# A change to a kernel

A Trainium2 kernel in raw Bass. Each change is traced through the code before it is run; then its result is given, and at the end why.

## The inputs

From the reference program:

~~~python
D_MODEL = 1024
BATCH = 1
SEQ = 256
DEPTH = 2
CHUNK = 64
Q_BLOCK = 128
ROPE_THETA = 10000.0
EPS = 1e-6
A_HEADS = 4
A_HEAD_DIM = 64
A_V_DIM = 2 * A_HEAD_DIM
B_HEADS = 8
B_KV_HEADS = 2
B_HEAD_DIM = 64
WINDOW = 128
WINDOW_CHUNKS = WINDOW // CHUNK
A_Q = A_HEADS * 2 * A_HEAD_DIM
A_K = A_HEADS * 2 * A_HEAD_DIM
A_V = A_HEADS * A_V_DIM
B_Q = B_HEADS * B_HEAD_DIM
B_K = B_KV_HEADS * B_HEAD_DIM
B_V = B_KV_HEADS * B_HEAD_DIM
L0_IN = A_Q + A_K + A_V + B_Q + B_K + B_V
L0_OUT = A_V + B_Q
L0_SPLIT = (A_Q, A_Q + A_K, A_Q + A_K + A_V, A_Q + A_K + A_V + B_Q,
            A_Q + A_K + A_V + B_Q + B_K)
C_HEADS = 16
C_Q_RANK = 256
C_KV_RANK = 128
C_NOPE = 64
C_ROPE = 32
C_V = 64
C_QK = C_NOPE + C_ROPE
C_IN = C_Q_RANK + C_KV_RANK + C_ROPE
C_OUT = C_HEADS * C_V
D_FF = 2816
N_EXPERTS = 8
TOP_K = 2
D_FF_EXPERT = 3584
kernel_name = "hybrid_diff_swa_mla_moe_trunk"
_drawn_inputs = setup_inputs
def setup_inputs(seed: int = 0) -> dict:
    key = jax.random.key(seed)
    ks = jax.random.split(key, 32)
    def w(k, shape, fan_in):
        return jax.random.normal(k, shape, jnp.float32) * fan_in ** -0.5
    def gain(k, n):
        return 1.0 + 0.05 * jax.random.normal(k, (n,), jnp.float32)
    return {
        "x": jax.random.normal(ks[0], (BATCH, SEQ, D_MODEL), jnp.float32),
        "l0_norm_attn": gain(ks[1], D_MODEL),
        "l0_w_in": w(ks[2], (D_MODEL, L0_IN), D_MODEL),
        "l0_a_q_norm": gain(ks[3], A_HEAD_DIM),
        "l0_a_k_norm": gain(ks[4], A_HEAD_DIM),
        "l0_a_lambda": 0.1 * jax.random.normal(ks[5], (4, A_HEAD_DIM), jnp.float32),
        "l0_a_subln": gain(ks[6], A_V_DIM),
        "l0_b_q_norm": gain(ks[7], B_HEAD_DIM),
        "l0_b_k_norm": gain(ks[8], B_HEAD_DIM),
        "l0_b_sinks": 0.5 * jax.random.normal(ks[9], (B_HEADS,), jnp.float32),
        "l0_w_out": w(ks[10], (L0_OUT, D_MODEL), L0_OUT),
        "l0_norm_ffn": gain(ks[11], D_MODEL),
        "l0_ffn_w_gu": w(ks[12], (D_MODEL, 2 * D_FF), D_MODEL),
        "l0_ffn_w_down": w(ks[13], (D_FF, D_MODEL), D_FF),
        "l1_norm_attn": gain(ks[14], D_MODEL),
        "l1_c_w_in": w(ks[15], (D_MODEL, C_IN), D_MODEL),
        "l1_c_q_lora_norm": gain(ks[16], C_Q_RANK),
        "l1_c_kv_lora_norm": gain(ks[17], C_KV_RANK),
        "l1_c_w_uq": w(ks[18], (C_Q_RANK, C_HEADS * C_QK), C_Q_RANK),
        "l1_c_w_ukv": w(ks[19], (C_KV_RANK, C_HEADS * (C_NOPE + C_V)), C_KV_RANK),
        "l1_c_q_norm": gain(ks[20], C_QK),
        "l1_c_k_norm": gain(ks[21], C_QK),
        "l1_c_w_out": w(ks[22], (C_OUT, D_MODEL), C_OUT),
        "l1_norm_ffn": gain(ks[23], D_MODEL),
        "l1_router": w(ks[24], (D_MODEL, N_EXPERTS), D_MODEL),
        "l1_exp_w_gu": w(ks[25], (N_EXPERTS, D_MODEL, 2 * D_FF_EXPERT), D_MODEL),
        "l1_exp_w_down": w(ks[26], (N_EXPERTS, D_FF_EXPERT, D_MODEL), D_FF_EXPERT),
    }
def setup_inputs(seed=0):
    import zlib
    import numpy as np
    out = dict(_drawn_inputs(seed))
    spreads = {}
    factors = {'l0_b_q_norm': 4.691,
     'l0_b_k_norm': 4.711,
     'l0_b_sinks': 8.0,
     'l1_c_q_lora_norm': 3.955,
     'l1_c_kv_lora_norm': 3.08,
     'l1_c_q_norm': 8.0,
     'l1_c_k_norm': 4.146}
    for name, (base, spread) in spreads.items():
        noise = np.random.default_rng([zlib.crc32(name.encode()), seed]).standard_normal(out[name].shape)
        drawn = base * np.exp(spread * noise) if base else spread * noise
        out[name] = __import__('jax').numpy.asarray(drawn.astype(out[name].dtype))
    for name, factor in factors.items():
        out[name] = (out[name] * factor).astype(out[name].dtype)
    return out
~~~

## The kernel

This version passes the check below. Parts that the changes do not touch are left out, as marked.

~~~python
import math
import numpy as np
import concourse.bass as bass
from concourse import mybir
from contextlib import ExitStack
P = 128
D = 1024
SEQ = 256
NT = SEQ // P
KC = D // P
CHUNK = 64
EPS = 1e-6
# ... lines 13 to 26 left out
COLS = 512
# ... lines 28 to 48 left out
def ffn_pieces():
# ... lines 50 to 52 left out
    for k, w in chunks:
        step = PIECE // w
        for kind in ("ffn_g", "ffn_u"):
            out += [(kind, k, c, c + step, w) for c in range(0, KC, step)]
# ... lines 57 to 85 left out
GROUPS_AT = (3, 2, 3, 3, 2, 3, 3, 2)
# ... lines 87 to 89 left out
assert min(GROUPS_AT[0], NG) * GROUP + (PASSES - 1) * CAP >= SEQ
assert SEQ * 2 // 5 <= 64 + (PASSES - 1) * CAP
# ... lines 92 to 118 left out
def gather_of(i):
    return max(i0 for i0 in GATHERS if i0 <= i)
def groups_before(p, i):
    if p == 0:
        return sum(GROUPS_AT[:i])
    return sum(GROUPS_AT) + NG * (NE * (p - 1) + i)
GU_BANKS = ((0, 1, 2), (6, 0, 1), (0, 1, 2), (0, 1, 2))
GU_BANKS0 = ((0, 1, 2), (6, 7, 0), (0, 1, 2), (0, 1, 2))
def bank_user(banks, k, g, ng):
    uses = [(kk, gg) for kk in range(k) for gg in range(ng) if banks[kk][gg] == banks[k][g]]
    return uses[-1] if uses else None
def scatters_before(p, i):
    if p == 0:
        return 4 * sum(at < i for at in SCATTER_AT) + (4 if i > NE else 0)
# ... lines 133 to 139 stand in the diff
SLAB = 1152
HI_AHEAD = (3, 4, 6)
LO_AHEAD = (5, 6)
U0 = len(STREAM)
SLAB_HOMES = 15
FREE_HOME = SLAB_HOMES + LATE_HOMES
EARLY_HOME = FREE_HOME + FREE_HOMES
RESIDUAL_HOME = EARLY_HOME + len(EARLY)
def ring_slot(u):
    return (u + 1) % RING
LAST_RING = [max(u for u in range(U0) if ring_slot(u) == k) for k in range(RING)]
LAST_SPLIT = [max(u for u in range(U0) if u % SLOTS == k) for k in range(SLOTS)]
RING_PAIRS = sorted(range(0, RING, 2), key=lambda k: LAST_RING[k])
SPLIT_PAIRS = sorted(range(SLOTS), key=lambda k: LAST_SPLIT[k])
# ... lines 154 to 225 left out
def build(nc, A):
# ... lines 227 to 229 left out
    with ctx:
        def sb(name, shape, dt=f32):
            return ctx.enter_context(nc.sbuf_tensor(name, shape, dt))
        def sem(name):
            return ctx.enter_context(nc.semaphore(name))
        sb("slab", [P, 15 * PIECE])
        arena = sb("arena", [P, 17696])
# ... lines 237 to 244 left out
        x = sb("x_res", [P, NT, D])
        h = sb("h_tok", [P, NT, D])
        hT_hi = placed("hT_hi", [P, KC, SEQ], f32r, 12)
        hT_lo = placed("hT_lo", [P, KC, SEQ], f32r, 13)
        aT_hi = placed("aT_hi", [P, 4, SEQ], f32r, 14)
        aT_lo = placed("aT_lo", [P, 4, SEQ], f32r, 14.5)
        ident = sb("ident", [P, P])
        stat = sb("stat", [P, sum(R_COLS)])
        neg_half = sb("neg_half", [P, 26])
        misc = arena[:, 17184:17440]
        subln = misc[:, 0:A_VD]
        rw = misc[:, 128:192].rearrange("p (c e) -> p c e", c=KC)
        q_scale = misc[:, 192:256].rearrange("p (k t n) -> p k t n", k=2, t=NT)
        rw_gained = arena[:, 17440:17696].rearrange("p (c n) -> p c n", c=KC)
        slot_gates = sb("slot_gates", [P, SPLIT_BLOCKS])
        rinv = sb("rinv", [P, NT, 16])
        lam = sb("lam", [P, 8])
        gains = sb("gains", [P, N_GAINS + 2 * B_HEADS])
        sinks = gains[:, N_GAINS:].rearrange("p (k n) -> p k n", k=2)
        ffn_scale = sb("ffn_scale", [P, NT, 2])
        nmax = sb("nmax", [1, 1])
        nmax_i = sb("nmax_i", [1, 1], i32)
# ... lines 267 to 273 stand in the diff
        arena1 = arena[:, 1312:6432]
        arena2 = arena[:, 6432:14624]
        arena3 = arena[:, 14624:17184]
        def home(k):
            if k < SLAB_HOMES:
                return homes[:, k, :]
            if k >= FREE_HOME:
                return free_homes[:, k - FREE_HOME, :]
            o = 2048 + (k - SLAB_HOMES) * PIECE
            return arena2[:, o:o + PIECE]
        def quarter(k, j):
            if k < EARLY_HOME:
                return home(k)[:, j * COLS:(j + 1) * COLS]
            if k == RESIDUAL_HOME:
# ... lines 288 to 308 left out
        qkT0 = arena2[:, 0:13 * SEQ].rearrange("p (s n) -> p s n", s=13)
        qT1 = arena2[:, 0:16 * SEQ].rearrange("p (s n) -> p s n", s=16)
        kT1 = arena2[:, 16 * SEQ:32 * SEQ].rearrange("p (s n) -> p s n", s=16)
        z1 = arena2[:, 16 * SEQ:16 * SEQ + NT * C_IN].rearrange("p (t n) -> p t n", t=NT)
        x_cols = arena3[:, 0:KC * SEQ].rearrange("p (c n) -> p c n", c=KC)
        logits_T = arena3[:, 2048:2048 + SEQ]
        idle = arena2[:, 0:COLS]
        onehot = home(SLAB_HOMES)[:, 0:NT * NE * CAP].rearrange("p (t e s) -> p t e s", t=NT, e=NE)
        scatT_all = home(SLAB_HOMES + 2).rearrange("p (e n) -> p e n", e=NE)
        scatT = arena[:, 17440:17696]
        packed = arena[:, 4128:4128 + NT * SLOT0[NE]].rearrange("p (t s) -> p t s", t=NT)
        last_gated = arena[:, 8288:8416].rearrange("p (t s) -> p t s", t=NT)
        scat_blocks = [rounded(f"scat{b}", 256, o) for b, o in enumerate((1024, 17184, 3872, 16928, 17440))]
        y_exp = arena[:, 7264:8288]
        y_blocks = (y_exp, arena[:, 5472:6496])
        act_exp = arena3[:, 1536:2304].rearrange("p (g n) -> p g n", g=NG)
        gate = arena3[:, 0:1536].rearrange("p (g n) -> p g n", g=NG)
        last_weights = (triu, ones)
        raw_gains = arena3[:, D:D + 4 * HD].rearrange("p (k d) -> p k d", k=4)
        raw_lam = arena3[:, D + 256:D + 512].rearrange("p (k d) -> p k d", k=4)
        raw_gains1 = tabs[:, 512:704].rearrange("p (k d) -> p k d", k=2)
        sq = arena3[:, 0:1024]
# ... lines 331 to 336 stand in the diff
        hflat = h[:, :, :].rearrange("p t n -> p (t n)")
        rope_tmp = hflat[:, 1536:2048]
        q1 = (hflat[:, 0:1536], arena3[:, 1024:2560])
        tab0 = tabs[:, 0:1024].rearrange("p (k t c d) -> p k t c d", k=4, t=NT, c=2)
        tab1 = tabs[:, 0:512].rearrange("p (k t c) -> p k t c", k=2, t=NT)
        PS = ctx.enter_context(nc.psum_tensor("PS", [P, 8, COLS], f32))
        def bank(b):
            return PS[:, b, :]
        x_loaded = [sem(f"x_loaded{t}") for t in range(NT)]
        gains_loaded = sem("gains_loaded")
        idle_set = sem("idle_set")
        ident_loaded = sem("ident_loaded")
        early_loaded = sem("early_loaded")
        tab_in = sem("tab_in")
# ... lines 351 to 381 left out
        qkT_ready = sem("qkT_ready")
        scored = sem("scored")
        first_tile = sem("first_tile_done")
        qkT_copied = sem("qkT_copied")
# ... lines 386 to 392 left out
        exp_done = sem("exp_done")
        probs_summed = sem("probs_summed")
        probs_ready = sem("probs_ready")
        probs_transposed = sem("probs_transposed")
# ... lines 397 to 435 left out
        def per(value, e, step):
            return value if e is None else e * step + value
# ... lines 438 to 441 left out
        def _(sp):
# ... lines 443 to 467 left out
            def load_tables():
                sp.dma_start(arena3[:, D:D + 8 * HD], A["head_gains0"].partition_broadcast(P)).then_inc(tab_in, 16)
                sp.dma_start(arena[:, 0:288], A["rope"]).then_inc(tab_in, 16)
                sp.dma_start(misc[:, 0:192], A["subln_router"]).then_inc(early_loaded, 16)
# ... lines 472 to 478 left out
            for u, piece in enumerate(STREAM):
# ... lines 480 to 483 left out
                elif u == first(FFN) + RING:
                    sp.wait_ge(pv_done, 16)
                    load_gains1()
            def first_free(k, count):
                if k < RING:
                    sp.wait_ge(lo_ready, 2 * (LAST_RING[k + count - 1] + 1))
                elif k < RING + 2 * SLOTS:
                    sp.wait_ge(used, LAST_SPLIT[(k - RING) // 2] + 1)
                elif k < 14:
                    sp.wait_ge(used, U0)
                elif k == 14:
                    sp.wait_ge(used, first(FFN) + len(FFN))
                elif k < FREE_HOME:
                    sp.wait_ge(scored, 16)
                elif k == RESIDUAL_HOME:
                    sp.wait_ge(routed, 1)
                    sp.wait_ge(h_ready, NT)
                elif k >= EARLY_HOME:
# ... lines 502 to 504 left out
            def main_pass():
                e, at = 0, 0
                freed = [None] * PLACES
                for q, m0, m1 in TRANSFERS:
                    k, count = PLACE_AT[q]
                    tables = k == SLAB_HOMES and freed[q] is None
                    if tables:
                        load_router()
                    if freed[q] is None:
# ... lines 514 to 546 left out
            most = sp.value_load(nmax_i[0:1, 0:1], min_val=0, max_val=SEQ)
# ... lines 548 to 622 left out
        def _(a):
# ... lines 624 to 628 left out
            def split_piece(u, n):
# ... lines 630 to 633 left out
                for half in halves:
                    for o0, o1, g in half:
                        hi, src = w_hi[:, u % SLOTS, o0:o1], ring[:, ring_slot(u), o0:o1]
                        if g is None:
# ... lines 638 to 645 left out
            def after(u, task=None):
                if task is not None:
# ... lines 648 to 652 left out
                a.activation(dst, src, ACT.Copy).then_inc(hi_split, 1)
            def split_half(i, t, g, b):
                split_bank(i, hT_hi[:, 4 * g:4 * g + 4, t * P:(t + 1) * P], bank(b).rearrange("p (c n) -> p c n", c=4))
            def gained_half(t, g, b):
                a.wait_ge(transposed, X_NORM0 + 2 * g + t + 1)
                for c in range(4 * g, 4 * g + 4):
                    ins = a.activation(hT_hi[:, c, t * P:(t + 1) * P], bank(b)[:, (c % 4) * P:(c % 4 + 1) * P], ACT.Copy,
                                       scale=gains[:, c:c + 1])
                ins.then_inc(hi_split, 1)
            def norm_square(r, t, out):
                a.activation(out, x[:, t, :], ACT.Square,
                             accum_out=stat[:, R_OFF[r + t]:R_OFF[r + t] + 1]).then_inc(squared, 1)
            def attention(s0, kind, ahead, i0):
                def exps(i):
# ... lines 667 to 684 stand in the diff
                def copy_probs(j):
                    t, p = j // 8, j % 8
                    nb = (t + 1) * (1 if kind == "AB" and p < 4 else 2)
                    a.wait_ge(probs_transposed, s0 + j + 1)
                    if j >= 2:
                        a.wait_ge(pv_done, s0 + j - 1)
                    a.activation(probsT[:, j % 2, 0:nb, :],
                                 bank(2 + j % 2)[:, 0:nb * P].rearrange("p (b n) -> p b n", b=nb),
                                 ACT.Copy).then_inc(probsT_ready, 1)
                    if kind == "AB" and p == 5:
                        a.wait_ge(pv_done, s0 + 8 * t + 4)
                        for hd in range(A_HEADS):
                            c = R_OFF[R_SUB + t] + hd
# ... lines 698 to 715 left out
            a.dma_start(ident[:, :], A["ident"]).then_inc(ident_loaded, 16)
# ... lines 717 to 733 left out
            for i, (_, n, c0, c1, w) in enumerate(IN0):
                def task():
# ... lines 736 to 752 left out
                    if q == 1:
                        a.wait_ge(lam_exp, 1)
                        a.activation(lam[:, 2:4], lam[:, 0:2], ACT.Exp).then_inc(lam_exp, 1)
# ... lines 756 to 760 left out
            def copy_heads(i, dst, b):
                a.wait_ge(qk_transposed, i + 1)
                a.activation(dst, b, ACT.Copy).then_inc(qkT_ready, 1)
# ... lines 764 to 768 left out
            attention(0, "AB", range(len(IN0) - LATE, len(IN0)), X_MERGE0)
# ... lines 770 to 781 left out
            for i, (name, k, c0, c1, w) in enumerate(FFN):
# ... lines 783 to 790 left out
                def split_act(kk, ww):
                    for t in range(NT):
                        nj = ww // P
                        split_bank(X_FFN + 2 * kk + t, aT_hi[:, 0:nj, t * P:(t + 1) * P],
# ... lines 795 to 802 left out
                elif (name == "ffn_u" and c1 == KC and k == 0) or \
                        (name == "ffn_d" and transposes_act(k, c1)):
                    after(f0 + i, acts)
                elif i + 1 < len(FFN):
# ... lines 807 to 889 left out
            attention(16, "C", [first(UQ) + i for i in range(len(UQ))], X_MERGE1)
# ... lines 891 to 903 left out
            for t in range(NT):
                o = R_OFF[R_NORM3 + t]
                a.activation(rt[:, NE * t:NE * (t + 1)], rt[:, 16 + NE * t:16 + NE * (t + 1)], ACT.Exp,
# ... lines 907 to 952 left out
            def expert(p, i, e, ng, last):
# ... lines 954 to 965 left out
                for k in range(SETS):
                    for g in range(ng):
# ... lines 968 to 970 left out
                        a.activation(gate[0:64, g, :], PS[0:64, gu_banks[k][g], :], ACT.Tanh, scale=0.5)\
# ... lines 972 to 981 left out
                for g in range(ng):
                    set_done(SETS, g, EXP.index(("gu", SETS, KC // 2 - 1)))
                    a.activation(gate[0:64, g, :], PS[64:P, gu_banks[SETS][g], :], ACT.Copy).then_inc(odd_copied, 1)
                for g in range(ng):
                    a.wait_ge(set3_added, per(gb + g + 1, e, NG))
                    a.activation(PS[0:GROUP, gu_banks[SETS][g], :], gate[0:GROUP, g, :], ACT.Tanh, scale=0.5)\
# ... lines 988 to 990 left out
                elif p and not last:
                    copy_tokens_loop(p, i + 1, e)
                for g in range(ng):
# ... lines 994 to 997 left out
                    a.activation(gate[64:P, g, :], PS[64:P, 3 + g, :], ACT.Copy).then_inc(y_odd, 1)
# ... lines 999 to 1002 left out
            most = a.value_load(nmax_i[0:1, 0:1], min_val=0, max_val=SEQ)
# ... lines 1004 to 1011 left out
        def _(v):
# ... lines 1013 to 1017 left out
            def split_part(u, k):
                halves = piece_halves(u)
                v.wait_ge(hi_ready, 2 * u + (k + 1 if len(halves) == 2 else 2))
                for o0, o1, g in halves[k]:
                    lo, src = w_lo[:, u % SLOTS, o0:o1], ring[:, ring_slot(u), o0:o1]
                    hi = w_hi[:, u % SLOTS, o0:o1].bitcast(f32)
                    if g is None:
# ... lines 1025 to 1036 left out
            def after(u, task=None):
                if task is not None:
# ... lines 1039 to 1061 left out
            def rotate(zt, nh, width, lead, half, cos, sin):
                s = zt.rearrange("p (s n) -> p s n", n=width)
                tmp = rope_tmp[:, 0:nh * 2 * half].rearrange("p (s n) -> p s n", n=2 * half)
                link(v.tensor_tensor(tmp[:, :, 0:half], s[:, :, lead + half:lead + 2 * half],
                                     bc(sin[:, 0:half], 1, nh), ALU.mult))
                link(v.tensor_tensor(tmp[:, :, half:2 * half], s[:, :, lead:lead + half],
                                     bc(sin[:, half:2 * half], 1, nh), ALU.mult))
                link(v.tensor_tensor(s, s, bc(cos, 1, nh), ALU.mult))
                return v.tensor_tensor(s[:, :, lead:], s[:, :, lead:], tmp, ALU.add)
            def query_scale(t, c0, r, nh, scale):
                s = stat[:, R_OFF[r]:R_OFF[r] + nh]
                link(v.tensor_scalar(q_scale[:, 0, t, c0:c0 + nh], s, scale, None, ALU.mult))
                link(v.tensor_scalar(q_scale[:, 1, t, c0:c0 + nh], s, -scale, None, ALU.mult))
            def attention(s0, kind, ahead, i0):
# ... lines 1076 to 1084 stand in the diff
                    if kind == "AB" and j >= 2:
                        if t == 1:
                            link(ins)
                            ins = v.memset(sc[CHUNK:P, :, :, 0:CHUNK], NEG)
                        link(ins)
                        link(v.tensor_reduce(fields[:, 0], sc[:, :, :, 0:nk], AX.X, ALU.max))
                        link(v.tensor_tensor(fields[:, 5], fields[:, 0], scale, ALU.mult))
                        link(v.tensor_tensor(fields[:, 1], fields[:, 5], sink_of(1, j), ALU.min))
                        v.tensor_tensor(fields[:, 3], fields[:, 1], sink_of(0, j), ALU.add)\
                            .then_inc(bias_ready, 1)
                    else:
                        link(ins)
                        link(v.tensor_reduce(fields[:, 0], sc[:, :, :, 0:nk], AX.X, ALU.max))
                        v.tensor_tensor(fields[:, 1], fields[:, 0], scale, ALU.mult).then_inc(bias_ready, 1)
                def sink_of(k, j):
                    return sinks[:, k, :].rearrange("p (m s) -> p m s", m=2)[:, :, 2 * j - 4:2 * j - 2]
# ... lines 1101 to 1111 stand in the diff
                    elif j >= 2:
                        link(v.tensor_tensor(fields[:, 2], fields[:, 2], fields[:, 4], ALU.add))
                        link(v.reciprocal(rinv[:, t, 0:8].rearrange("p (m s) -> p m s", m=2)[:, :, 2 * j - 4:2 * j - 2],
                                          fields[:, 2]))
                    else:
                        link(v.reciprocal(sm[:, 24:28], sm[:, 8:12]))
                        v.tensor_scalar(sm[:, 28:30], sm[:, 26:28], lam[:, 4:5], None, ALU.mult)
                        for s in range(2):
                            p0 = probs[:, i % 2, s, 0, 0:nk]
                            ins = v.tensor_scalar(p0, p0, sm[:, 24 + s:25 + s], None, ALU.mult)
                        link(ins)
                        for s in range(2):
                            p0, p1 = probs[:, i % 2, s, 0, 0:nk], probs[:, i % 2, s, 1, 0:nk]
                            v.scalar_tensor_tensor(out=p0, in0=p1, scalar=sm[:, 28 + s:29 + s], in1=p0,
                                                   op0=ALU.mult, op1=ALU.add).then_inc(probs_ready, 1)
                    if kind == "AB" and j == 3:
                        v.wait_ge(squared, 11 + t)
                        mean_square(R_SUB + t, 1.0 / A_VD)
                def final(t, g):
                    v.wait_ge(pv_done, s0 + 8 * t + 4 * g + 4)
                    if kind == "AB" and g:
                        ins = v.tensor_tensor(h[:, t, 512:1024].rearrange("p (s n) -> p s n", n=HD),
                                              bank(5).rearrange("p (s n) -> p s n", n=HD),
                                              bc(rinv[:, t, 0:8], 2, HD), ALU.mult)
                    elif kind == "AB":
                        o = R_OFF[R_SUB + t]
                        v.wait_ge(rstd_ready, R_SUB + t + 1)
                        ha = h[:, t, 0:512].rearrange("p (s n) -> p s n", n=A_VD)
                        link(v.tensor_tensor(ha, bank(4).rearrange("p (s n) -> p s n", n=A_VD),
                                             bc(stat[:, o:o + 4], 2, A_VD), ALU.mult))
                        ins = v.tensor_tensor(ha, ha, bc(subln[:, :], 1, A_HEADS), ALU.mult)
                    else:
                        ins = v.tensor_tensor(h[:, t, g * 512:(g + 1) * 512].rearrange("p (s n) -> p s n", n=C_V),
                                              bank(4 + g).rearrange("p (s n) -> p s n", n=C_V),
                                              bc(rinv[:, t, 8 * g:8 * g + 8], 2, C_V), ALU.mult)
# ... lines 1147 to 1155 stand in the diff
                    if j == 6:
                        split_half(i0 + 1, 0, 1, 1)
                    if j in LO_AHEAD:
                        split_ahead(ahead[LO_AHEAD.index(j)])
                    if j % 4 == (2 if kind == "C" else 3):
                        final(j // 4, 0)
                    if j % 4 == 3:
                        final(j // 4, 1)
                split_half(i0 + 2, 1, 0, 4)
                split_half(i0 + 3, 1, 1, 5)
                split_ahead(ahead[2])
            def add_residual(t, n, b):
                xs = x[:, t, n * COLS:(n + 1) * COLS]
                v.tensor_tensor(xs, xs, b, ALU.add).then_inc(x_updated, 1)
            def residual(pieces, k, between):
                u0 = first(pieces)
                v.wait_ge(early_out, 1 if pieces is OUT0 else 2)
# ... lines 1173 to 1175 left out
                between()
# ... lines 1177 to 1240 left out
            def copy_heads(i, dst, b):
                v.wait_ge(qk_transposed, i + 1)
                v.tensor_copy(dst, b).then_inc(qkT_copied, 1)
# ... lines 1244 to 1251 left out
            attention(0, "AB", range(len(IN0) - LATE, len(IN0)), X_MERGE0)
# ... lines 1253 to 1271 left out
            for i, (name, k, c0, c1, w) in enumerate(FFN):
# ... lines 1273 to 1284 left out
                def split_act(kk, ww):
                    nj = ww // P
                    for t in range(NT):
                        s = (slice(None), slice(0, nj), slice(t * P, (t + 1) * P))
                        split_bank(X_FFN + 2 * kk + t, aT_lo[s], aT_hi[s],
# ... lines 1290 to 1294 left out
                elif name == "ffn_u" and c1 == KC:
# ... lines 1296 to 1298 left out
                elif name == "ffn_d" and transposes_act(k, c1):
                    after(f0 + i, acts)
                elif name == "ffn_u" and k == 0:
                    first_gates()
                    split_ahead(f0 + i)
                elif i + 2 < len(FFN):
# ... lines 1305 to 1393 left out
            attention(16, "C", [first(UQ) + i for i in range(len(UQ))], X_MERGE1)
# ... lines 1395 to 1405 left out
            v.tensor_copy(logits_T, bank(4)[:, 0:SEQ]).then_inc(logits_out, 1)
# ... lines 1407 to 1445 left out
            def gates_by_slot():
# ... lines 1447 to 1450 left out
                for r, b0, b1 in ((P, 0, last), (n, last, last + 1)):
                    by_expert = PS[0:r, 7, NE * b0:NE * b1].rearrange("p (b e) -> p b e", e=NE)
# ... lines 1453 to 1521 left out
            def silu_first(gu_banks, k, g):
                for j in range(2):
                    c = slice(256 * j, 256 * (j + 1))
                    ins = v.scalar_tensor_tensor(out=act_exp[64 * j:64 * (j + 1), g, :], in0=gate[0:64, g, c], scalar=1.0,
                                                 in1=PS[0:64, gu_banks[k][g], c], op0=ALU.add, op1=ALU.mult)
                ins.then_inc(half_silu, 1)
            def silu_second(gu_banks, k, g):
                for j in range(2):
                    half, c = act_exp[64 * j:64 * (j + 1), g, :], slice(256 * j, 256 * (j + 1))
                    ins = v.scalar_tensor_tensor(out=half, in0=half, scalar=0.5, in1=PS[64:P, gu_banks[k][g], c],
                                                 op0=ALU.mult, op1=ALU.mult)
                ins.then_inc(act_ready, 1)
            def expert(p, i, e, ng):
# ... lines 1535 to 1565 left out
                for g in range(ng):
                    v.wait_ge(odd_copied, per(gb + g + 1, e, NG))
                    v.tensor_tensor(gate[0:64, g, :], gate[0:64, g, :], PS[0:64, gu_banks[SETS][g], :], ALU.add)\
                        .then_inc(set3_added, 1)
                turned(SETS)
                for g in range(ng + 2):
                    if g < ng:
                        v.wait_ge(gate_ready, per(hb + ng * SETS + g + 1, e, 4 * NG))
                        b = gu_banks[SETS][g]
                        v.scalar_tensor_tensor(out=PS[GROUP:64, b, :], in0=PS[0:GROUP, b, :], scalar=1.0,
                                               in1=gate[0:GROUP, g, :], op0=ALU.add, op1=ALU.mult)\
                            .then_inc(half_silu, 1)
                    if 0 < g <= ng:
                        v.wait_ge(half_silu, per(hb + ng * SETS + g, e, 4 * NG))
                        for j in range(4):
                            c = slice(P * j, P * (j + 1))
                            ins = v.scalar_tensor_tensor(out=act_exp[GROUP * j:GROUP * (j + 1), g - 1, 0:P],
                                                         in0=PS[GROUP:64, gu_banks[SETS][g - 1], c], scalar=0.5,
# ... lines 1584 to 1587 left out
                for n in range(2):
                    for g in range(ng):
# ... lines 1590 to 1593 left out
                        v.tensor_tensor(y_blocks[b % 2][o:o + GROUP, n * COLS:(n + 1) * COLS],
                                        gate[64 + r:64 + r + GROUP, g, :], PS[r:r + GROUP, 3 + g, :], ALU.add)\
# ... lines 1596 to 1602 left out
            most = v.value_load(nmax_i[0:1, 0:1], min_val=0, max_val=SEQ)
# ... lines 1604 to 1620 left out
        def _(pe):
# ... lines 1622 to 1625 left out
            def keep_clock(b, n):
                for _ in range(n):
                    pe.matmul(bank(b), hT_hi[:, 0, 0:P], hT_hi[:, 0:2, :].rearrange("p c n -> p (c n)"),
                              start=True, stop=True)
# ... lines 1630 to 1632 left out
            def transpose_half(src, t, g, b):
                for c in range(4):
                    cc = 4 * g + c
                    ins = pe.transpose(bank(b)[:, c * P:(c + 1) * P], src[:, t, cc * P:(cc + 1) * P], ident[:, :])
# ... lines 1637 to 1645 left out
                    ins.then_inc(used, 1)
            def piece_products(u, t, out):
                return chunk_products(u, t, out, STREAM[u][2], STREAM[u][3])
            def chunk_products(u, t, out, k0, k1):
                c0, w = STREAM[u][2], STREAM[u][4]
                s = u % SLOTS
                for c in range(k0, k1):
                    o = (c - c0) * w
                    piece_wait(u, o)
                    ins = product(out, hT_hi[:, c, t * P:(t + 1) * P], hT_lo[:, c, t * P:(t + 1) * P],
                                  w_hi[:, s, o:o + w], w_lo[:, s, o:o + w], c == 0, c == KC - 1)
                return ins
            def attention(s0, kind, pieces, i0, between=None):
                m0, u0 = s0 // 4, first(pieces)
# ... lines 1660 to 1667 stand in the diff
                            if kind == "AB":
                                r = slice(m * HD, (m + 1) * HD)
                                q = qkT0[r, p if p < 4 else 8 + p - 4, t * P:(t + 1) * P]
                                kk = qkT0[r, 4 + p if p < 4 else 12, 0:nk]
# ... lines 1672 to 1678 stand in the diff
                    maps = 1 if kind == "AB" and p < 4 else 2
                    if maps == 1:
                        pe.wait_ge(probs_ready, 4 * t + p + 1)
                    else:
                        pe.wait_ge(exp_done, s0 + i + 1)
                    if i >= 2:
                        pe.wait_ge(probsT_ready, s0 + i - 1)
                    for m in range(maps):
# ... lines 1687 to 1693 stand in the diff
                    pe.wait_ge(probsT_ready, s0 + i + 1)
                    if i == 8:
                        pe.wait_ge(merged, m0 + 1)
                    if i == 12:
                        pe.wait_ge(lo_split, i0 + 1)
                    maps = 1 if kind == "AB" and p < 4 else 2
                    for m in range(maps):
                        if kind == "AB" and p < 4:
                            out = bank(4)[:, p * P:(p + 1) * P]
                            col, w = ZA_V + p * A_VD, A_VD
                        elif kind == "AB":
                            hd = p - 4 + 4 * m
                            out = bank(5)[:, hd * HD:(hd + 1) * HD]
                            col, w = ZB_V + m * HD, HD
                        else:
                            hd = 2 * p + m
                            out = bank(4 + hd // 8)[:, (hd % 8) * C_V:(hd % 8 + 1) * C_V]
                            col, w = hd * C_V, C_V
                        for b in range(t + 1):
                            vv = (z if kind == "AB" else v1)[:, b, col:col + w]
                            ins = pe.matmul(out, probsT[:, i % 2, m * (t + 1) + b, :], vv,
# ... lines 1715 to 1729 stand in the diff
                    if i == 5:
                        pe.wait_ge(exp_done, s0 + 14)
                        transpose_half(h, 0, 1, 1)
                        for _ in range(FILL_LATE[kind]):
                            pe.matmul(bank(0)[:, 0:SEQ], ident[:, :], x[:, 0, 0:SEQ], start=True, stop=True)
                    if i == 7:
                        chunk_products(u0, 0, bank(0), 0, 1)
                    values(2 * i)
                    values(2 * i + 1)
                    if i == 4:
                        pe.wait_ge(merged, m0 + 2)
                        transpose_half(h, 0, 0, 5)
                chunk_products(u0, 0, bank(0), 1, 2)
# ... lines 1743 to 1756 left out
            idle_clock(7, 3, SEQ)
# ... lines 1758 to 1767 left out
            for t in range(NT):
                pe.wait_ge(qk_normed, 3 + t)
                for g in range(4):
                    for j in range(4 * g, min(4 * g + 4, 13)):
# ... lines 1772 to 1775 left out
                        ins = pe.transpose(bank(4 * t + g)[:, (j % 4) * P:(j % 4 + 1) * P], src, ident[:, :])
                    ins.then_inc(qk_transposed, 1)
            pe.wait_ge(qkT_ready, 4)
            pe.wait_ge(qkT_copied, 4)
            attention(0, "AB", OUT0, X_MERGE0)
# ... lines 1781 to 1800 left out
            def transpose_act(k, t, w):
                pe.wait_ge(act_ready, 2 * k + t + 1)
                for j in range(w // P):
                    ins = pe.transpose(bank(2 + t)[:, j * P:(j + 1) * P], act[:, t, j * P:(j + 1) * P], ident[:, :])
                ins.then_inc(transposed, 1)
            for i, (name, k, c0, c1, w) in enumerate(FFN):
                u = f0 + i
                s = u % SLOTS
                for t in range(NT):
# ... lines 1810 to 1812 left out
                    elif i == 1:
# ... lines 1814 to 1863 left out
            def transpose_lora(t):
                pe.wait_ge(evacuated, 11 + t)
                for c in range(3):
                    ins = pe.transpose(bank(6 + t)[:, c * P:(c + 1) * P], z1[:, t, c * P:(c + 1) * P], ident[:, :])
# ... lines 1868 to 1885 left out
            for t in range(NT):
                pe.wait_ge((v_copied, v_ready)[t], 1)
                for n in range(len(UQ)):
# ... lines 1889 to 1897 left out
                    elif n == len(UQ) - 1:
                        ins.then_inc(first_tile, 1)
            def transpose_heads1(src, bank0):
                for g in range(4):
                    for j in range(4):
                        hd = 4 * g + j
                        ins = pe.transpose(bank(bank0 + g)[0:C_QK, j * P:(j + 1) * P],
                                           src[:, hd * C_QK:(hd + 1) * C_QK], ident[:, :])
                    ins.then_inc(qk_transposed, 1)
            for t in range(NT):
                pe.wait_ge(qk_normed, 5 + t)
                pe.wait_ge(q_evac, 3 * t + 3)
                transpose_heads1(k1[:, t, :], 4 * t)
            pe.wait_ge(qk_normed, 7)
            pe.wait_ge(qkT_ready, 7)
            pe.wait_ge(qkT_copied, 5)
# ... lines 1914 to 1923 stand in the diff
            def token_clock(b, n):
                for _ in range(n):
                    pe.matmul(bank(b)[:, 0:SEQ], x_cols[:, 0, 0:P], x_cols[:, 0, :], start=True, stop=True)
            def logits(half):
                for q in range(4):
                    c = 4 * half + q
                    ins = pe.matmul(PS[GROUP * q:GROUP * (q + 1), 4, 0:SEQ], rw_gained[:, c, :], x_cols[:, c, :],
                                    start=half == 0, stop=half == 1)
                return ins
            pe.wait_ge(x_updated, 11)
            transpose_half(x, 0, 1, 1)
            pe.wait_ge(x_copied, 1)
            pe.wait_ge(x_copied_odd, 1)
# ... lines 1937 to 1999 left out
            def transpose_scatters():
                pe.wait_ge(onehot_ready, MARKS + NT)
                for b in range(6):
                    s0, s1 = BLOCK0[b], BLOCK0[b + 1]
                    for t in range(NT):
                        o = 256 * (b % 2) + P * t
                        src = packed[:, t, s0:s1] if b < SPLIT_BLOCKS else last_gated[:, t, :]
                        ins = pe.transpose(bank(3 + b // 2)[0:s1 - s0, o:o + P], src, ident[:, :])
                    if b % 2:
                        ins.then_inc(scat_transposed, 1)
                for b in range(SPLIT_BLOCKS):
                    s0, s1 = BLOCK0[b], BLOCK0[b + 1]
                    for t in range(NT):
                        ins = pe.matmul(PS[0:s1 - s0, 7, NE * b:NE * (b + 1)], packed[:, t, s0:s1],
                                        sorted_gates[:, 8 * t:8 * t + NE], start=t == 0, stop=t == NT - 1)
                ins.then_inc(gates_out, 1)
            def transpose_scatters_loop(p):
                pe.wait_ge(onehot_ready, MARKS + NT + 4 * p)
                for b in range(4):
                    for j in range(4):
                        e, t = 2 * b + j // 2, j % 2
                        ins = pe.transpose(bank(SCAT_BANKS[b])[0:CAP, j * P:(j + 1) * P], onehot_gated[:, t, e, :],
                                           ident[:, :])
# ... lines 2023 to 2026 left out
            def expert(p, i, e, ng, last):
# ... lines 2028 to 2036 left out
                for n, (kind, k, c) in enumerate(EXP):
                    if kind == "gu" and k == 0:
                        if p == 0 and i == 0:
                            pe.wait_ge(xT_ready, c + 1)
                        elif p == 0 and c == 0:
                            pe.wait_ge(xT_ready, KC * sum(i0 <= i for i0 in GATHERS))
                        elif c == 0:
                            pe.wait_ge(xT_ready, per(KC * (len(GATHERS) + NE * (p - 1) + i + 1), e, KC))
                    if kind == "gu" and k == 1 and c == 0 and p == 0 and i == 0:
                        pe.wait_ge(order_ready, 1)
                    if kind == "d" and c == 0:
                        if k == 0 and p:
                            pe.wait_ge(scat_added, per(sb_ + 4, e, 4))
                        elif k == 0 and i in SCATTER_AT:
                            pe.wait_ge(scat_added, sb_ + 4)
                        elif k == 0 and i == TURN_AT:
# ... lines 2053 to 2065 left out
                    for g in range(ng):
                        if kind == "gu":
                            if c == 0:
                                user = bank_user(gu_banks, k, g, ng)
                                if user:
                                    before = ng * user[0] + user[1] + 1
                                elif k == 0 and (p or i):
                                    before = 0 if p else min(g + 1, GROUPS_AT[i - 1]) - GROUPS_AT[i - 1]
                                else:
                                    before = None
                                if before is not None:
                                    pe.wait_ge(act_ready, per(ab + before, e, 4 * NG))
                            end = c == (KC if k < SETS else KC // 2) - 1
                            for q in range(4):
                                cc = c if k < SETS else 2 * c + q // 2
                                ins = pe.matmul(PS[GROUP * q:GROUP * (q + 1), gu_banks[k][g], :],
# ... lines 2082 to 2085 left out
                        else:
# ... lines 2087 to 2089 left out
                            for q in range(4):
                                ins = pe.matmul(PS[GROUP * q:GROUP * (q + 1), 3 + g, :], tokens_T(k, c, q // 2, g),
# ... lines 2092 to 2095 left out
                    if kind == "gu" and k == 0 and c == KC - 1:
# ... lines 2097 to 2100 left out
                        elif i in SCATTER_AT:
                            pe.wait_ge(y_lo_ready, list(SCATTER_AT).index(i) + 1)
                            scatter_split(SCATTER_AT[i], ADD_BANKS)
                        elif i == TURN_AT:
                            pe.wait_ge(y_ready, 2 * gb)
                            transpose_scatters()
                    if kind == "d" and k == SETS - 1 and c == CHUNKS_DN - 2:
# ... lines 2108 to 2111 left out
                        elif p and not last:
# ... lines 2113 to 2119 left out
            for w in (COLS, SEQ):
                pe.matmul(bank(7)[:, 0:w], ident[:, :], packed[:, 0, 0:w], start=True, stop=True)
# ... lines 2122 to 2125 left out
            most = pe.value_load(nmax_i[0:1, 0:1], min_val=0, max_val=SEQ)
# ... lines 2127 to 2159 left out
def shape_tables():
    def rope(dim):
        inv = (np.float32(10000.0) ** (-np.arange(0, dim, 2, dtype=np.float32) / np.float32(dim))).astype(np.float32)
        ang = np.arange(SEQ, dtype=np.float32)[:, None] * inv[None, :]
# ... lines 2164 to 2173 left out
    return {
        "slot_of": slot_of, "ident": np.eye(P), "rope": np.concatenate([angles[t * P:(t + 1) * P] for t in range(NT)], 1),
# ... lines 2176 to 2178 left out
def expert_tiles(gu, down):
    tiles = np.empty((NE, P, NU, PIECE), np.float32)
    halves = gu.reshape(NE, KC, P, 2, FFE)
    for n, (kind, k, c) in enumerate(EXP):
        if kind == "d":
# ... lines 2184 to 2190 left out
        elif k < SETS:
# ... lines 2192 to 2196 left out
def kernel(**inputs):
# ... lines 2198 to 2212 left out
    for name, arr in data.items():
        arrays[f"in_{name}"] = arr
        A[name] = nc.dram_tensor(f"in_{name}", arr.shape, mybir.dt.from_np(arr.dtype), kind="ExternalInput").ap()
    A["out"] = nc.dram_tensor("out_0", data["x"].shape, mybir.dt.float32, kind="ExternalOutput").ap()
# ... lines 2217 to 2219 left out
~~~

## The check

Each version is built for the chip and then run in the instruction-level simulator with its race detector on. The run must end, and the outputs must be finite and agree with the reference within bounds. A version can fail by a data race, a semaphore race, a deadlock, NaN or inf, wrong values, a read of memory that it has not written, or a refusal by the build. The simulator fills memory that was never written with NaN and refuses most reads of bytes that still belong to an earlier tile. The race detector takes semaphore waits and drains, with what follows from them, as order. Queue order serves between TensorE's matmuls and transposes, except in the row-tile case below; on another engine it does not order a compute instruction's write after an earlier compute instruction's read, whatever the distance. It also counts as data races, when nothing orders them, two engines on one PSUM bank and 32-partition quadrant, reads included; two matmuls from different row tiles of one tiling mode into one bank and quadrant; and two Pool instructions in which different Q7 cores both read or both write the same 16 partitions, the cores being counted from each operand's start partition. A wait on an engine's compute instruction covers its earlier compute instructions. Most reads of SBUF or PSUM bytes last written under another tensor's name are refused, padding included.

## Change 1, to the kernel above

~~~diff
--- before.py
+++ after.py
@@ -133,7 +133,7 @@
     return 4 * len(SCATTER_AT) + 4 + 4 * (NE + 1) * (p - 1) + 4 * i
 STREAM = IN0 + OUT0 + FFN + IN1 + UKV + UQ + OUT1
 FILL_LATE = {"AB": 3, "C": 0}
-FILL = {"AB": (9, 3, 3, 3, 7), "C": (3, 3, 3, 3, 1)}
+FILL = {"AB": (9, 3, 3, 3, 7), "C": (3, 3, 1, 1, 0)}
 SCAT_BANKS = (3, 4, 5, 7)
 ADD_BANKS = (3, 4, 5, 7)
 LAST_BANKS = (0, 1, 2, 6)
@@ -267,7 +267,8 @@
         ids_i = sb("ids_i", [1, NE], i32)
         free_homes = sb("free_homes", [P, FREE_HOMES, PIECE])
         slot_of = arena[:, 8416:8456].rearrange("p (b e) -> p b e", b=SPLIT_BLOCKS)
-        small = misc[:, 128:192].rearrange("p (k n) -> p k n", k=2)
+        small = {"AB": misc[:, 128:192].rearrange("p (k n) -> p k n", k=2),
+                 "C": misc[:, 128:192].rearrange("p (k n) -> p k n", k=4)}
         k_rope = arena[:, 992:1128].rearrange("p (t n) -> p t n", t=NT)
         rope = arena[:, 0:288].rearrange("p (t n) -> p t n", t=NT)
         tabs = arena[:, 288:1312]
@@ -331,6 +332,20 @@
         k_sq = arena3[:, 0:1024]
         q_sq = arena2[:, 2560:4096]
         probs = arena3[:, 0:2048].rearrange("p (b s m n) -> p b s m n", b=2, s=2, m=2)
+        def scores_of(kind, i):
+            nk = P * (i // 4 + 1)
+            if kind == "C" and i < 4:
+                return PS[:, (0, 1, 6, 7)[i], :].rearrange("p (m s n) -> p m s n", m=2, s=2)
+            b = 6 * (i % 2)
+            return PS[:, b:b + 2, :].rearrange("p m (s n) -> p m s n", s=2)[:, :, :, 0:nk]
+        def probs_of(kind, i):
+            if kind == "C" and i < 4:
+                return arena3[:, 512 * i:512 * (i + 1)].rearrange("p (s m n) -> p s m n", s=2, m=2)
+            return probs[:, i % 2, :, :, 0:P * (i // 4 + 1)]
+        def shares(kind, i):
+            if kind == "C" and i < 6:
+                return 0 if i < 4 else 2 * i - 6
+            return max(i - 1, 0)
         probsT = tabs[:, 0:1024].rearrange("p (b m n) -> p b m n", b=2, m=4)
         sig = arena3[:, 0:1024].rearrange("p (b n) -> p b n", b=2)
         act = arena3[:, 1024:2048].rearrange("p (b n) -> p b n", b=2)
@@ -667,18 +682,17 @@
                     t, j = i // 4, i % 4
                     nk = P * (t + 1)
                     a.wait_ge(bias_ready, s0 // 2 + i + 1)
-                    if i >= 2:
-                        a.wait_ge(probs_transposed, s0 + 2 * i - 2)
+                    if shares(kind, i):
+                        a.wait_ge(probs_transposed, s0 + 2 * shares(kind, i))
                         if kind == "C":
-                            a.wait_ge(probs_summed, i - 1)
-                    sm = small[:, i % 2, :]
+                            a.wait_ge(probs_summed, shares(kind, i))
+                    sm = small[kind][:, i % (2 if kind == "AB" else 4), :]
                     if kind == "AB" and j >= 2:
                         a.activation(sm[:, 16:20], sm[:, 12:16], ACT.Exp)
                     for s in range(2):
                         for m in range(2):
                             o, c = 2 * m + s, 4 * j + 2 * s + m
-                            ins = a.activation(probs[:, i % 2, s, m, 0:nk],
-                                               bank(6 * (i % 2) + m)[:, s * SEQ:s * SEQ + nk], ACT.Exp,
+                            ins = a.activation(probs_of(kind, i)[:, s, m, :], scores_of(kind, i)[:, m, s, :], ACT.Exp,
                                                bias=sm[:, 4 + o:5 + o], scale=q_scale[:, 0, t, c:c + 1],
                                                accum_out=sm[:, 8 + o:9 + o] if kind == "AB" else None)
                         ins.then_inc(exp_done, 1)
@@ -1076,9 +1090,8 @@
                 def front(i):
                     t, j = i // 4, i % 4
                     nk = P * (t + 1)
-                    b = 6 * (i % 2)
-                    sc = PS[:, b:b + 2, :].rearrange("p m (s n) -> p m s n", s=2)
-                    fields = small[:, i % 2, :].rearrange("p (f m s) -> p f m s", m=2, s=2)
+                    sc = scores_of(kind, i)
+                    fields = small[kind][:, i % (2 if kind == "AB" else 4), :].rearrange("p (f m s) -> p f m s", m=2, s=2)
                     scale = q_scale[:, 1, t, 4 * j:4 * j + 4].rearrange("p (s m) -> p m s", s=2)
                     v.wait_ge(scored, s0 // 2 + i + 1)
                     ins = v.memset(sc[0:CHUNK, :, :, nk - CHUNK:nk], NEG)
@@ -1101,11 +1114,11 @@
                 def back(i):
                     t, j = i // 4, i % 4
                     nk = P * (t + 1)
-                    sm = small[:, i % 2, :]
+                    sm = small[kind][:, i % (2 if kind == "AB" else 4), :]
                     fields = sm.rearrange("p (f m s) -> p f m s", m=2, s=2)
                     v.wait_ge(exp_done, s0 + 2 * i + 2)
                     if kind == "C":
-                        v.tensor_reduce(fields[:, 2], probs[:, i % 2, :, :, 0:nk].rearrange("p s m n -> p m s n"),
+                        v.tensor_reduce(fields[:, 2], probs_of(kind, i).rearrange("p s m n -> p m s n"),
                                         AX.X, ALU.add).then_inc(probs_summed, 1)
                         v.wait_ge(probs_summed, i + 1)
                         link(v.reciprocal(rinv[:, t, 4 * j:4 * j + 4].rearrange("p (s m) -> p m s", s=2), fields[:, 2]))
@@ -1147,9 +1160,14 @@
                     ins.then_inc(merged, 1)
                 front(0)
                 front(1)
+                if kind == "C":
+                    front(2)
                 for j in range(8):
                     back(j)
-                    if j + 2 < 8:
+                    if kind == "C" and j < 2:
+                        if j == 0:
+                            front(3)
+                    elif j + 2 < 8:
                         front(j + 2)
                     if j == 5:
                         split_half(i0, 0, 0, 5)
@@ -1660,8 +1678,8 @@
                 def scores(i):
                     t = i // 4
                     nk = P * (t + 1)
-                    if i >= 2:
-                        pe.wait_ge(exp_done, s0 + 2 * i - 2)
+                    if shares(kind, i):
+                        pe.wait_ge(exp_done, s0 + 2 * shares(kind, i))
                     for s in range(2):
                         p = 2 * (i % 4) + s
                         for m in range(2):
@@ -1672,7 +1690,7 @@
                             else:
                                 q = qT1[0:C_QK, 2 * p + m, t * P:(t + 1) * P]
                                 kk = kT1[0:C_QK, 2 * p + m, 0:nk]
-                            ins = pe.matmul(bank(6 * (i % 2) + m)[:, s * SEQ:s * SEQ + nk], q, kk, start=True, stop=True)
+                            ins = pe.matmul(scores_of(kind, i)[:, m, s, :], q, kk, start=True, stop=True)
                     ins.then_inc(scored, 1)
                 def transposes(i):
                     t, p = i // 8, i % 8
@@ -1687,7 +1705,7 @@
                         for b in range(t + 1):
                             j = m * (t + 1) + b
                             ins = pe.transpose(bank(2 + i % 2)[:, j * P:(j + 1) * P],
-                                               probs[:, i // 2 % 2, i % 2, m, b * P:(b + 1) * P], ident[:, :])
+                                               probs_of(kind, i // 2)[:, i % 2, m, b * P:(b + 1) * P], ident[:, :])
                     ins.then_inc(probs_transposed, 1)
                 def values(i):
                     t, p = i // 8, i % 8
@@ -1715,15 +1733,18 @@
                                             start=b == 0, stop=b == t)
                     ins.then_inc(pv_done, 1)
                 scores(0)
-                if between is not None:
+                scores(1)
+                if kind == "C":
+                    pe.wait_ge(qkT_ready, 13)
+                    pe.wait_ge(qkT_copied, 7)
+                    scores(2)
+                    scores(3)
                     between()
-                scores(1)
-                if between is not None:
                     pe.wait_ge(qkT_ready, 17)
                 for i in range(8):
                     if i < len(FILL[kind]):
                         keep_clock(2, FILL[kind][i])
-                    if i + 2 < 8:
+                    if i + 2 < 8 and (kind == "AB" or i > 1):
                         scores(i + 2)
                     transposes(2 * i)
                     transposes(2 * i + 1)
@@ -1914,10 +1935,8 @@
             transpose_heads1(q1[0], 0)
             pe.wait_ge(qkT_ready, 12)
             def last_heads():
-                keep_clock(6, 12)
+                keep_clock(2, 8)
                 pe.wait_ge(qk_normed, 8)
-                pe.wait_ge(qkT_ready, 13)
-                pe.wait_ge(qkT_copied, 7)
                 transpose_heads1(q1[1], 2)
             attention(16, "C", OUT1, X_MERGE1, last_heads)
             rest_of_out(OUT1, X_MERGE1, 9, (0, 2))
~~~

### Trace

1. Hunks in order.
- FILL["C"] becomes (3,3,1,1,0): fewer dummy matmuls in bank 2.
- `small` becomes a dict: AB keeps two slots of 32 columns, C gets four of 16, both on misc[:,128:192].
- `scores_of`, `probs_of` and `shares` are new. C i<4 takes one bank each (0, 1, 6, 7) and arena3[512i:512i+512].
- ACT exps: waits on probs_transposed and probs_summed, probs destination and score source.
- DVE front and back: score, small and probs views.
- DVE order for C: front(2) moves before back(0), front(3) after back(0).
- PE scores: exp_done wait and output. PE transposes: source.
- PE prologue: for C, four scores come before `between()`, and the waits on 13 and 7 move ahead of scores(2).
- last_heads: the clock filler moves from bank 6 to bank 2, and its two waits leave.

2. Is AB unchanged? `shares` gives max(i-1,0). At i=2 the waits are s0+2, and 2*i-2 was also 2. At i=7 both give 12. `scores_of` gives banks 6*(i%2)+m at columns s*256, and probs slices to nk. The m=0 and m=1 matmuls, on rows 0:64 and 64:128, still go to different banks. AB emits the same accesses.

3. Shapes for C. A small slot of 16 columns as "(f m s)" has f=4. C uses fields 0, 1 and 2, and `sm[:, 4 + o]` with o=2m+s is field 1. `accum_out` and fields 4 and 5 belong to AB alone. Scores for i<4 are 4 maps × 128 fp32 = 512 columns, exactly one 2 KiB bank. Each matmul is a complete start/stop group, so clearing has_written for the bank loses no sum (the Trainium skill's PSUM page: bits are cleared, data is not). All C scores contract rows 0:96, one row tile, so the shared bank is not a cross-row-tile case.

4. May scores(1) run with only `qkT_ready, 12` behind it? It reads heads 4..7 at tile 0 and writes bank 1. C has 16 transposed groups: 8 k, 4 q0, 4 q1. ACT makes 17-4=13 copies and DVE 7-4=3. Waits 7 and 5 cover the tile-0 k groups before q0 is transposed into banks 0..3. The former scores(0) wrote both banks 0 and 1 after wait 12, so ACT's copies of q0 groups 0 and 1 must lie within 12. Group 1 is heads 4..7. Both the operands and bank 1 are therefore ready.

5. scores(2) and scores(3) write banks 6 and 7, which held tile-1 k groups, and read q groups 2 and 3. `pe.wait_ge(qkT_ready, 13)` and `pe.wait_ge(qkT_copied, 7)` come first and cover all 12 k and q0 groups. The removed last_heads waits are these same two, now earlier on the same queue. keep_clock(2, 8) overwrites q0 group 2 in bank 2 after its copy; banks 3..5 are covered too. Keeping the filler in bank 6 would have met the live scores(2), but it moved.

6. Overlap: `q1[1]` is arena3[1024:2560]. probs_of("C",2) is arena3[1024:1536] and probs_of("C",3) is [1536:2048]. scored for i=2 and 3 now precedes the q1[1] transposes, and shares is 0, so can exps(2) overwrite q while PE reads it? Formerly scores(2) came after `pe.wait_ge(qkT_ready, 17)`. Increments 14..17 are ACT copies. If any stood after exps(2) in ACT's queue, the passing kernel would have deadlocked: exps(2) needs bias_ready, that needs scored, and that needed 17. The ACT order outside exps is not changed, so all four copies precede exps(2). The helper's `a.wait_ge(qk_transposed, i + 1)` shows each copy waiting on its transpose; the call lines for the last four are left out. The last copy's wait covers every read of q1[1], so ACT is held before it writes there.

7. exps(0) and exps(1) could precede those copies, but they write only arena3[0:1024]. q1[1] starts at 1024. The older k_sq and sq contents there predate DVE's front, through whose bias_ready both exps pass.

8. Reuse of probs.
- exps(4) writes 0:1024, formerly i=0,1: it waits for probs_transposed s0+4 and summed 2. Right.
- exps(5) writes 1024:2048, formerly i=2,3: s0+8 and 4. Right.
- exps(6): share 5, covering i=4. exps(7): share 6, covering i=5.
Every slot is released by both PE's transpose and DVE's reduction.

9. Reuse of banks. scores(4) takes banks 0 and 1 after exp_done s0+4, so exps 0 and 1 are done, and DVE's fronts precede those. scores(5) takes 6 and 7 after s0+8. scores(6) waits 10 and scores(7) waits 12. The loop issues scores(4) at i=2 through scores(7) at i=5, so each index appears once. The late transpose into bank 1 still waits s0+14, which is exps(6).

10. DVE order for C: front 0,1,2, back 0, front 3, back 1, back 2, front 4, back 3, front 5 and so on to front 7 after back 5. All eight appear in order, so bias_ready values match. Slot i%4: front(4) rewrites slot 0 after back(0) waited exp_done; front(5) rewrites slot 1 after back(3). Reads by ACT and DVE have ended. The reciprocal's read of field 2 is linked, and back(4) comes much later.

11. Cycle? PE issues scores(0..3) needing only 12, 13 and 7; copied 7 precedes DVE's attention, which has no hook in its body. DVE front(2) before back(0) needs scored 11, already issued. PE then waits qk_normed 8, produced before the fronts, and 17. ACT may sit in exps(0) or exps(1), both of which are fed. Later, scores(5) waits exp_done s0+8 as formerly, and front(3) follows back(0) alone. exps(4) needs transposes 0..3, from loop trips 0 and 1. Nothing closes a cycle.

12. Fillers: keep_clock(2, n) at i=1..3 follows values(2i-1), whose wait on probsT_ready covers ACT's read of bank 2; a count of 0 is an empty loop. At i=0 it follows wait 17, so the head copy from bank 2 is done. Ordering holds there.

13. load_router's waits are left out. small keeps its byte range and its last use in back(7). No new tensor name or allocation appears.

14. Weighing: no printed line yields a fault. The riskiest access is exps(2) writing arena3[1024:1536] over q1[1], ordered by ACT's own head copies ahead of it, as the old wait on `qkT_ready, 17` forces. The forecast is that the version passes, with residual doubt on left-out ACT and router-load lines.

Verdict before the run: it passes the check (chance of passing: 87 in 100).

### Result

The version passed the check. It also gave the right result on a Trainium2 chip.

## Why change 1 passed

A near version was refused by the build:

~~~text
AssertionError: ran out of SBUF while allocating tensor small (dt.float32[128, 4, 32]); need 512B, have 32B (base=229312, top=229344)
  line 2231, in kernel: build(nc, A)
  line 270, in build: small = sb("small", [P, 4, 32])
  line 232, in sb: return ctx.enter_context(nc.sbuf_tensor(name, shape, dt))
~~~

From that version to this one (the hunks that bear on the fault; 12 others are left out):

~~~diff
--- before.py
+++ after.py
@@ -268,5 +268,6 @@
         free_homes = sb("free_homes", [P, FREE_HOMES, PIECE])
         slot_of = arena[:, 8416:8456].rearrange("p (b e) -> p b e", b=SPLIT_BLOCKS)
-        small = sb("small", [P, 4, 32])
+        small = {"AB": misc[:, 128:192].rearrange("p (k n) -> p k n", k=2),
+                 "C": misc[:, 128:192].rearrange("p (k n) -> p k n", k=4)}
         k_rope = arena[:, 992:1128].rearrange("p (t n) -> p t n", t=NT)
         rope = arena[:, 0:288].rearrange("p (t n) -> p t n", t=NT)
~~~

Two places could most easily break. The first is space. Score groups 0 to 3 of C are now in flight together, and their statistics are given four slots, `i % 4`; on the Vector engine at most three are live at once, since front(3) follows back(0). The near version bought them with `small = sb("small", [P, 4, 32])`: 4 × 32 fp32 is 512 B per partition, and the message says 32 B were left. This version allocates nothing. `"C": misc[:, 128:192].rearrange("p (k n) -> p k n", k=4)` cuts the same 64 columns (256 B) into four slots of 16. C uses only fields 0, 1 and 2, four columns each, so 12 of 16. AB reaches column 29 and keeps two slots of 32.

The second is arena3. `probs_of("C", 2)` and `probs_of("C", 3)` lie over `q1[1]`, and scores 2 and 3 now precede its transposes. `a.wait_ge(qk_transposed, i + 1)` puts each head copy after its transpose. The old `pe.wait_ge(qkT_ready, 17)` before scores(2) shows that the last four ACT copies precede exps(2); otherwise the passing kernel would have hung. The ACT call lines are left out, so this rests on that inference and on the clean run. The near version stopped at allocation, so its other lines are not run. The deciding rule for space is in the message, and for order in the code and the check.

The trace in hindsight. The forecast was right. Step 6 decides the arena3 overlap, and step 3 shows that 16 columns suffice for a C slot. Step 13 notes that nothing is allocated, which is what separates this version from the refused one, though it does not weigh space as a risk. Recounted: `shares` gives 2, 4, 5, 6 for i = 4 to 7; 16 head groups are 13 ACT and 3 DVE copies; exps(2) waits for a bias that follows scored 11. Steps 4, 6 and 11 infer the order of left-out head copies and of the `qk_normed` increment; step 13 leaves `load_router`'s waits open. The pass settles those doubts for the checker. The chip's right result agrees but does not prove every order.

To carry over. When more groups of a pipeline are put in flight in a nearly full SBUF, check whether their scratch slots fit inside existing bytes by counting the fields each kind uses. Then trace which engine's own earlier instructions order the new early writes after the last reads of the overlaid buffer.
